# A change to a kernel

A Trainium2 kernel in raw Bass. Each change is traced through the code before it is run; then its result is given, and at the end why.

## The inputs

From the reference program:

~~~python
D_MODEL = 2048
BATCH = 1
SEQ = 256
DEPTH = 1
HEAD_DIM = 128
MIX_WIDTH = D_MODEL
NSA_HEADS = MIX_WIDTH // 2 // HEAD_DIM
NSA_KV_GROUPS = 2
NSA_HPG = NSA_HEADS // NSA_KV_GROUPS
MOBA_HEADS = MIX_WIDTH // 2 // HEAD_DIM
CMP_LEN = 32
CMP_STRIDE = 16
CMP_HIDDEN = HEAD_DIM
SEL_LEN = 64
SEL_TOPK = 16
WINDOW = 512
MOBA_BLOCK = 256
MOBA_TOPK = 3
D_FF = 4 * D_MODEL
ROPE_THETA = 10000.0
EPS = 1e-6
NSA_Q_CHUNK = 64
MOBA_Q_CHUNK = 16
NSA_Q_W = NSA_HEADS * HEAD_DIM
NSA_KV_W = NSA_KV_GROUPS * HEAD_DIM
NSA_GATE_W = 3 * NSA_HEADS
MOBA_W = MOBA_HEADS * HEAD_DIM
IN_WIDTHS = (NSA_Q_W,) + (NSA_KV_W,) * 6 + (NSA_GATE_W, MOBA_W, MOBA_W, MOBA_W)
IN_COLS = sum(IN_WIDTHS)
CHUNK = 64
Q_BLOCK = 128
SB_HEAD_DIM = 128
SB_WIDTH = D_MODEL // 4
SB_HEADS = SB_WIDTH // SB_HEAD_DIM
FOX_HEAD_DIM = 128
FOX_WIDTH = D_MODEL // 4
FOX_HEADS = FOX_WIDTH // FOX_HEAD_DIM
RWKV_HEAD_DIM = 64
RWKV_WIDTH = D_MODEL // 2
RWKV_HEADS = RWKV_WIDTH // RWKV_HEAD_DIM
DECAY_LORA = 64
def setup_inputs(seed=0):
    out = dict(first_inputs(seed))
    for name, value in second_inputs(seed + 1).items():
        if name != "x":
            out[name + "_2"] = value
    return out
def setup_inputs(seed=0):
    import zlib
    import numpy as np
    out = dict(_drawn_inputs(seed))
    spreads = {}
    factors = {'pre_norm_mix': 2.926,
     'cmp_k_pos': 8.0,
     'pre_norm_ffn': 2.689,
     'post_norm_ffn': 2.793,
     'rwkv_a0_2': 2.833,
     'rwkv_k_k_2': 47.485,
     'rwkv_ln_w_2': 2.933,
     'rwkv_ln_b_2': 32.023,
     'cmp_v_pos': 8.0}
    for name, (base, spread) in spreads.items():
        noise = np.random.default_rng([zlib.crc32(name.encode()), seed]).standard_normal(out[name].shape)
        drawn = base * np.exp(spread * noise) if base else spread * noise
        out[name] = __import__('jax').numpy.asarray(drawn.astype(out[name].dtype))
    for name, factor in factors.items():
        out[name] = (out[name] * factor).astype(out[name].dtype)
    return out
~~~

## The kernel

This version passes the check below. Parts that the changes do not touch are left out, as marked.

~~~python
from contextlib import ExitStack
import numpy as np
import concourse.bass as bass
from concourse import mybir
F32 = mybir.dt.float32
F32R = mybir.dt.float32r
ACT = mybir.ActivationFunctionType
ALU = mybir.AluOpType
AX = mybir.AxisListType
P = 128
D = 2048
T = 256
KT = D // P
TT = T // P
# ... lines 15 to 18 left out
SCALE = DH ** -0.5
NEG = -1e30
STEP_K = 4
# ... lines 22 to 28 stand in the diff
QN, KC, VC, KS, VS, KW, VW, QM, KM, VM = 0, 8, 10, 12, 14, 16, 18, 20, 28, 36
PROJ1 = 44
GATES = 3 * NSA_H
# ... lines 32 to 48 left out
class Layers:
    def __init__(self, layers):
        self.at = {}
        t = lin = ada = g = 0
        for name, kind, groups, spg in layers:
            self.at[name] = dict(kind=kind, groups=groups, spg=spg, t0=t, l0=lin, a0=ada, g0=g)
# ... lines 55 to 61 stand in the diff
                ada += n
        self.order = [x[0] for x in layers]
    def __getitem__(self, name):
        return self.at[name]
    def unroll(self, name):
        L = self.at[name]
# ... lines 68 to 92 left out
    before = same & (i[:, None] < i[None, :])
    upto = same & (i[:, None] <= i[None, :])
    levels = [(i[:, None] // (2 * b) == i[None, :] // (2 * b)) & (i[:, None] // b % 2 == 0) & (i[None, :] // b % 2 == 1)
              for b in LEVELS]
    reset = np.tile((np.arange(T) % CHUNK != 0), (P, 1))
    return np.concatenate([np.zeros((P, P)), strict, same_head, before, upto, *levels, reset], axis=1).astype(np.float32)
# ... lines 99 to 105 stand in the diff
              ("up2_0", "lin", 8, 4), ("down2_0", "lin", 4, 8), ("up2_1", "lin", 8, 4), ("down2_1", "lin", 4, 8)]
    L = Layers(layers)
    def matrix(ap):
# ... lines 109 to 115 stand in the diff
               "w_out2": (matrix(a["w_out_2"]), 0, 0), "up2_0": (w_up2, 0, 0), "up2_1": (w_up2, 0, D_FF // 2),
               "down2_0": (w_down2, 0, 0), "down2_1": (w_down2, HT, 0)}
    top = [16512]
    def at(name, shape, dt, offset):
        return nc.alloc_sbuf_tensor_at(name, shape, dt, offset=offset)
# ... lines 121 to 128 left out
    actH = new("actH", [P, KT, T], F32R)
    actL = new("actL", [P, KT, T], F32R)
    RING0 = top[0]
    raw = new("raw", [P, RAW, STEP_K, GC])
    SPLIT0 = top[0]
    wH = new("wH", [P, SPLIT, STEP_K, GC], F32R)
    wL = new("wL", [P, SPLIT, STEP_K, GC], F32R)
    ada_acc = at("ada_acc", [P, 2, 2, GC], F32, SPLIT0 + 4 * SPLIT * STEP_K * GC)
# ... lines 137 to 140 left out
    vecs = new("vecs", [P, len(VECS), KT])
    mod = new("mod", [P, 6, KT])
    b_ada = new("b_ada", [P, 6, KT])
    cvec = new("cvec", [P, KT])
    csig = new("csig", [P, KT])
    coef = new("coef", [P, 8, KT])
# ... lines 147 to 151 left out
    R0 = 229368 // 32 * 32 - 84 * 1024 - 512
    std = at("std", [P, T], F32, R0 + 83 * 1024)
# ... lines 154 to 162 left out
    x_f = at("x_f", [P, KT, T], F32, R0 + 16 * 1024)
# ... lines 164 to 170 left out
    sq = at("sq", [P, KT, T], F32, R0)
    K1 = 1024
    proj = at("proj", [P, PROJ1, T], F32, R0)
# ... lines 174 to 182 left out
    gw = at("gw", [P, KT, GATES], F32, GW0)
    gwH = at("gwH", [P, KT, GATES], F32R, GW0 + 4 * KT * GATES)
    assert GW0 + 8 * KT * GATES <= R0
    gwL = at("gwL", [P, KT, GATES], F32R, R0 + 76 * K1)
    chtok = at("chtok", [GROUPS * NCMP, 2, P], F32, R0 + 78 * K1)
    gate = at("gate", [P, TT, GATES], F32, R0 + 80 * K1)
    posk = at("posk", [P, 2, CMP_LEN], F32, R0 + 80 * K1 + 256)
    cw2 = at("cw2", [P, 2, P], F32, R0 + 80 * K1 + 512)
    chid = at("chid", [P, 2, GROUPS * NCMP], F32, R0 + 80 * K1 + 1568)
    kcT = at("kcT", [P, GROUPS * NCMP], F32, R0 + 80 * K1 + 1824)
    vc = at("vc", [NCMP, GROUPS, P], F32, R0 + 80 * K1 + 1952)
    pcmp = at("pcmp", [P, TT, 4, NCMP], F32, R0 + 74 * K1)
# ... lines 195 to 200 stand in the diff
    strict, same_head = c2[:, 0:2 * P], c2[:, 2 * P:3 * P]
    token_mask = c2[:, 3 * P:5 * P]
    level_mask = c2[:, 5 * P:(5 + len(LEVELS)) * P].rearrange("p (l n) -> p l n", l=len(LEVELS))
# ... lines 204 to 244 left out
    kk, nrm, k2, ka, rkk = d0, d1, d2, sg, d1
# ... lines 246 to 248 left out
    ps = nc.alloc_psum_tensor("ps", [P, 8, 512], F32)
    def flat(ap):
        return ap.rearrange("p a b -> p (a b)")
    def bank2(b):
        return flat(ps[:, b:b + 2, :])
    with ExitStack() as ctx:
        def sem(name):
            return ctx.enter_context(nc.semaphore(name))
        raw_in = [sem(f"raw_in{s}") for s in range(RAW)]
        wh_ready, wl_ready, step_done = sem("wh_ready"), sem("wl_ready"), sem("step_done")
        ada_sum, ada_rows, evacuated = sem("ada_sum"), sem("ada_rows"), sem("evacuated")
        consts_in, x_in, c1_in = sem("consts_in"), sem("x_in"), sem("c1_in")
        side_in = [sem(f"side_in{n}") for n in range(4)]
        csig_ready, mod_ready = sem("csig_ready"), sem("mod_ready")
        sq_ready, ssum_ready, std_ready = sem("sq_ready"), sem("ssum_ready"), sem("std_ready")
        y_ready, h_ready, act_ready, x_ready = sem("y_ready"), sem("h_ready"), sem("act_ready"), sem("x_ready")
        xT_done, xT_out = sem("xT_done"), sem("xT_out")
# ... lines 266 to 270 left out
        gw_in, gw_hi, gw_lo, gate_done, gate_ready = (sem(n) for n in ("gw_in", "gw_hi", "gw_lo", "gate_done", "gate_ready"))
# ... lines 272 to 314 left out
        def over_groups(eng, name, first, body):
# ... lines 316 to 323 left out
            elif turns:
                for r in range(U):
                    body(0, first + r)
            for r in range(n - first - turns * U):
                body(turns, first + r)
        def raw_loads(name, i, r, s):
# ... lines 330 to 335 stand in the diff
        def grp(name, i, r):
            return L[name]["g0"] + r + i * L.unroll(name)
        def done(name):
            l = L[name]
            return SPLIT + l["l0"] + l["groups"] * l["spg"]
# ... lines 341 to 350 left out
        for m in range(2):
            subs.append(("full", QM + 4 * m, [KM + 4 * m + h for h in range(4)], [4 + 4 * m + h for h in range(4)],
# ... lines 353 to 359 stand in the diff
        up_groups_before = {}
        seen_up = 0
        for name in L.order:
            if name.startswith("up"):
                up_groups_before[name] = L[name]["g0"] - seen_up
                seen_up += L[name]["groups"]
        block = ctx.enter_context(nc.Block())
        @block.sync
        def _(sp):
            sp.dma_start(cvec[:, :], a["c"]).then_inc(consts_in, 16)
            sp.dma_start(common[:, :], a["common"]).then_inc(consts_in, 16)
            sp.dma_start(vecs[:, :, :], a["vecs"]).then_inc(consts_in, 16)
            sp.dma_start(b_ada[:, :, :], a["b_ada"]).then_inc(consts_in, 16)
            sp.dma_start(x_f[:, :, :], matrix(a["x"])).then_inc(x_in, 16)
            def stream(name):
                l, U = L[name], L.unroll(name)
                w, k0, n0 = weights[name]
                def body(i, r):
                    for s in range(l["spg"]):
                        slot, _ = raw_loads(name, i, r, s)
                        if l["kind"] == "ada":
                            sp.wait_ge(ada_sum, STEP_K * (l["a0"] + r * 4 + s + 1) + i * (STEP_K * 4))
                        else:
                            sp.wait_ge(wl_ready, lin(name, i, r, s) + 1)
# ... lines 384 to 391 stand in the diff
                if l["kind"] == "ada":
                    if l["l0"]:
                        sp.wait_ge(wl_ready, RAW + l["l0"])
# ... lines 395 to 403 stand in the diff
            sp.wait_ge(roped, len(rope_pairs))
            sp.wait_ge(oL_ready, 4)
            sp.dma_start(c2[:, :], a["c2"]).then_inc(c2_in, 16)
            sp.dma_start(rwv[:, :], a["rwv"]).then_inc(c2_in, 16)
            stream("w_in2")
            sp.wait_ge(y_ready, 4 * (XB + 1))
            sp.dma_start(a["out"].rearrange("(p r) t -> p (r t)", p=P), x[:, :, :].rearrange("p a f -> p (a f)")).then_inc(x_out, 16)
            sp.wait_ge(zeroed, 1)
            with sp.Fori(0, RTURNS) as i:
                sp.wait_ge(lora_done, 1 + 3 * i)
                for part, src in ((slice(0, 64), "rwkv_w_up_2"), (slice(64, P), "rwkv_a_up_2")):
                    sp.dma_start(lw[part, 0, :], a[src][:, bass.ds(i * (RJ * P), RJ * P)]).then_inc(lw_in, 16)
                sp.dma_start(lw[:, 1, :], a["rwkv_g_up_2"][0:P, bass.ds(i * (RJ * P), RJ * P)]).then_inc(lw_in, 16)
                sp.dma_start(lw[96:P, 2, :], a["rwkv_g_up_2"][P:P + 32, bass.ds(i * (RJ * P), RJ * P)]).then_inc(lw_in, 16)
            sp.wait_ge(turn_done, RTURNS + 1)
            sp.wait_ge(x_out, 16)
            stream("gates2")
            sp.dma_start(x[:, :, :].rearrange("p a f -> p (a f)"), a["out"].rearrange("(p r) t -> p (r t)", p=P)).then_inc(x_back, 16)
            wa, wb, wc = (matrix(a[f"w_branch_{n}_2"]) for n in "abc")
            def branch_loads(i, r):
                for s, (w, k) in enumerate(((wa, 0), (wb, 0), (wc, 0), (wc, STEP_K))):
                    slot, _ = raw_loads("branch", i, r, s)
                    sp.wait_ge(wl_ready, lin("branch", i, r, s) + 1)
                    sp.dma_start(raw[:, slot, :, :], w[:, k:k + STEP_K, bass.ds(r * GC + i * (2 * GC), GC)]
                                 ).then_inc(raw_in[slot], 16)
# ... lines 429 to 431 left out
            for c in range(KT // GT):
                sp.wait_ge(outT_ready, c + 1)
                sp.dma_start(matrix(a["out"])[:, GT * c:GT * (c + 1), :], out_f[:, GT * c:GT * (c + 1), :]).then_inc(out_sem, 16)
            sp.wait_ge(out_sem, 16 * (KT // GT))
        @block.scalar
        def _(act):
# ... lines 438 to 447 stand in the diff
                i = (n - 2) // U
                evac(name, i, n - 1 - i * U)
            def layer(name, evac=None, done=0, when=1, before=None, rows=None):
                spg = L[name]["spg"]
                def body(i, r):
                    peeled = isinstance(i, int) and i == 0 and r == 0
                    for s in range(spg):
                        if not (peeled and s < done):
                            split(name, i, r, s)
                        if rows and peeled and s == min(5, spg - 1):
                            take_rows(*rows)
                        if before and peeled and s == min(1, spg - 1):
                            last_group(*before)
                        if evac and s == min(when, spg - 1) and not peeled:
                            evac(name, i, r - 1)
                over_groups(act, name, 1, body)
            def copy_to(dst, func=ACT.Copy):
                def evac(name, i, r):
                    act.wait_ge(step_done, SPLIT + lin(name, i, r, L[name]["spg"] - 1) + 1)
                    nc.scalar.activation(flat(dst[:, bass.ds(GT * r + i * (GT * L.unroll(name)), GT), :]),
                                         bank2(acc(name, r)), func).then_inc(evacuated, 1)
                return evac
# ... lines 470 to 481 left out
            def out_tokens(name, i, r):
                act.wait_ge(step_done, SPLIT + lin(name, i, r, L[name]["spg"] - 1) + 1)
                nc.scalar.activation(o[:, :, bass.ds(GC * r + i * (GC * L.unroll(name)), GC)], ps[:, acc(name, r):acc(name, r) + 2, :],
                                     ACT.Copy).then_inc(evacuated, 1)
            def token_squares(name, i, r):
                act.wait_ge(step_done, SPLIT + lin(name, i, r, L[name]["spg"] - 1) + 1)
# ... lines 488 to 491 left out
            def sum_squares(name, i, r):
                act.wait_ge(evacuated, 2 + grp(name, i, r) + 1)
# ... lines 494 to 497 left out
            def take_rows(m, dst):
                act.wait_ge(rows_done, m + 1)
                nc.scalar.activation(dst[:, :], ps[:, 4:8, :].rearrange("p a b -> p (a b)"), ACT.Copy).then_inc(rows_ready, 1)
            def root(n):
                act.wait_ge(ssum_ready, 4 * (n + 1))
                nc.scalar.activation(std[:, :], ps[:, 4, 0:T], ACT.Sqrt, bias=eps, scale=1.0 / D).then_inc(std_ready, 1)
            def pre_norm(n):
                act.wait_ge(x_in, 16)
# ... lines 506 to 513 stand in the diff
                    else:
                        for k in range(GT * c, GT * (c + 1)):
                            ins = nc.scalar.activation(actH[:, k, :], sq[:, k, :], ACT.Identity, bias=mod[:, shift, k:k + 1])
                    ins.then_inc(h_ready, 1)
# ... lines 518 to 530 left out
            act.wait_ge(consts_in, 64)
            nc.scalar.activation(csig[:, :], cvec[:, :], ACT.Sigmoid).then_inc(csig_ready, 1)
            pre_norm(0)
# ... lines 534 to 550 stand in the diff
            act.dma_start(posk[:, :, :], a["pos"]).then_inc(cmp_in, 16)
            act.dma_start(cw2[:, 0, :], a["cmp_k_w2"]).then_inc(cmp_in, 16)
            act.dma_start(cw2[:, 1, :], a["cmp_v_w2"]).then_inc(cmp_in, 16)
            for n in range(len(v_pairs)):
                act.wait_ge(vT_done, n + 1)
                nc.scalar.activation(vtok[:, 2 * n:2 * n + 2, :, :].rearrange("p a t d -> p (a t d)"),
                                     ps[:, 4 + n % 2, :], ACT.Copy).then_inc(vtok_ready, 1)
# ... lines 558 to 560 left out
            nc.scalar.activation(flat(chid[:, :, :]), ps[:, 6, 0:2 * GROUPS * NCMP], ACT.Copy).then_inc(cmp_hidT, 1)
# ... lines 562 to 566 left out
            def exps(b):
                kind = subs[b][0]
# ... lines 569 to 739 left out
            for c in range(KT // GT):
                act.wait_ge(outT_done, c + 1)
                nc.scalar.activation(flat(out_f[:, GT * c:GT * (c + 1), :]), bank2(4 + 2 * (c % 2)), ACT.Copy).then_inc(outT_ready, 1)
        @block.vector
        def _(dve):
            link = Chain(dve, dve_chain)
            dve.sem_inc(wl_ready, RAW)
            dve.sem_inc(hidL_ready, 1)
            dve.sem_inc(ada_sum, STEP_K * RAW)
            dve.sem_inc(ada_rows, 2)
# ... lines 750 to 756 stand in the diff
                                        ALU.subtract).then_inc(wl_ready, 1)
            def last_group(name, evac):
                n, U = L[name]["groups"], L.unroll(name)
                i = (n - 2) // U
                evac(name, i, n - 1 - i * U)
            def layer(name, evac=None, done=0, beside=None, before=None, rows=None, late=None):
                spg = L[name]["spg"]
                def body(i, r):
                    peeled = isinstance(i, int) and i == 0 and r == 0
                    for s in range(spg):
                        if not (peeled and s < done):
                            split(name, i, r, s)
                        if beside and not peeled:
                            beside(i, r, s)
                        if before and peeled and s == min(2, spg - 1):
                            last_group(*before)
                        if rows and peeled and s == min(3, spg - 3):
                            diagonals(*rows)
                        if evac and s == min(2, spg - 1) and not peeled:
                            evac(name, i, r - 1)
                        if late and s == spg - 1 and not peeled:
                            late(name, i, r - 1)
                over_groups(dve, name, 1, body)
# ... lines 780 to 807 left out
            def rstd(n):
                dve.wait_ge(std_ready, n + 1)
                link(nc.vector.reciprocal(std[:, :], std[:, :]))
            def tiles(c):
                return range(GT * c, GT * (c + 1))
# ... lines 813 to 828 left out
            def token_inputs(m, coefficient, shift, name):
                for c in range(KT // GT + 1):
                    if c < KT // GT:
                        dve.wait_ge(hT_done, 4 * (m - 1) + c + 1)
                        for k in tiles(c):
                            ins = nc.vector.tensor_scalar(sq[:, k, :], ps[:, 4 + k // 2 % 4, k % 2 * T:(k % 2 + 1) * T],
                                                          coef[:, coefficient, k:k + 1],
                                                          None if shift is None else mod[:, shift, k:k + 1], ALU.mult,
                                                          ALU.bypass if shift is None else ALU.add)
                        ins.then_inc(y_ready, 1)
                    if c:
                        dve.wait_ge(h_ready, 4 * m + c)
                        part = slice(GT * (c - 1), GT * c)
                        nc.vector.tensor_tensor(flat(actL[:, part, :]), flat(sq[:, part, :]),
# ... lines 843 to 867 stand in the diff
            def ada_step(g, s_, w, sums, i=0, per=0):
                for k in range(STEP_K):
                    n = s_ * STEP_K + k
                    if n < 2:
                        ins = nc.vector.tensor_scalar(sums[:, n % 2, :], w[:, k, :], csig[:, n:n + 1], None, ALU.mult)
                    else:
                        dve.wait_ge(ada_sum, STEP_K * RAW + 4 * STEP_K * g + n - 1 + i * (4 * STEP_K * per))
# ... lines 875 to 914 stand in the diff
                    ada(ada_next[0])
                    ada_next[0] += 1
            dve.wait_ge(evacuated, emptied("w_in"))
            ada_groups(ADA_BEFORE[0])
            for n, p in enumerate(rope_pairs):
# ... lines 920 to 923 left out
                nc.vector.tensor_tensor(proj[:, p:p + 2, :], rope_s[:, n % 2, :, :], rope_c[:, n % 2, :, :],
                                        ALU.add).then_inc(roped, 1)
# ... lines 926 to 961 left out
            def weights_of(b):
                kind, q, _, _, gk, _, _ = subs[b]
# ... lines 964 to 1239 left out
            for c in range(KT // GT):
                for t in range(TT):
                    part = x[:, t, GC * c:GC * (c + 1)]
                    ins = nc.vector.scalar_tensor_tensor(part, o[:, t, GC * c:GC * (c + 1)], rms[:, 0, t:t + 1], part, ALU.mult, ALU.add)
# ... lines 1244 to 1249 stand in the diff
                if n >= 2:
                    pool.wait_ge(roped, n - 1)
                nc.gpsimd.tensor_tensor(rope_c[:, n % 2, :, :], proj[:, p:p + 2, :],
# ... lines 1253 to 1302 left out
        def _(pe):
            pe.sem_inc(step_done, SPLIT)
            pe.sem_inc(evacuated, 2)
# ... lines 1306 to 1309 left out
                for k in range(GT):
                    ins = nc.tensor.matmul(ps[:, 4, 0:T], ones, src[:, k, :], start=(c == 0 and k == 0), stop=(c == 3 and k == GT - 1))
                ins.then_inc(ssum_ready, 1)
# ... lines 1313 to 1325 stand in the diff
                for j in range(GT):
                    ins = nc.tensor.transpose(ps[:, bank, j * P:(j + 1) * P], src[:, GT * c + j, t * P:(t + 1) * P], ident)
                return ins
# ... lines 1329 to 1333 left out
            def layer_t(name, xH, xL, arrives=None, rows=None):
                spg = L[name]["spg"]
                pe.wait_ge(evacuated, 2 + L[name]["g0"])
                def body(i, r):
                    pe.wait_ge(evacuated, grp(name, i, r) + 1)
                    peeled = isinstance(i, int) and i == 0 and r == 0
                    for s in range(spg):
                        if arrives and peeled:
                            pe.wait_ge(arrives[0], arrives[1] + s + 1)
                        pe.wait_ge(wl_ready, RAW + lin(name, i, r, s) + 1)
                        b = s % SPLIT
                        for k in range(STEP_K):
                            kk = s * STEP_K + k
                            for t in range(TT):
                                ts = slice(t * P, (t + 1) * P)
                                for j, (v, w) in enumerate(((xH, wH), (xH, wL), (xL, wH))):
                                    ins = nc.tensor.matmul(ps[:, acc(name, r) + t, :], v[:, kk, ts], w[:, b, k, :],
                                                           start=(kk == 0 and j == 0), stop=(kk == STEP_K * spg - 1 and j == 2),
                                                           skip_group_check=True)
                        ins.then_inc(step_done, 1)
# ... lines 1354 to 1356 left out
            def turned(m, parts):
                for c, t in parts:
                    if c >= 2:
                        pe.wait_ge(y_ready, 4 * (m + 1) + c - 1)
# ... lines 1361 to 1363 left out
                        ins = nc.tensor.transpose(ps[:, 4 + k // 2 % 4, k % 2 * T + t * P:k % 2 * T + (t + 1) * P],
                                                  z_t[:, t, k * P:(k + 1) * P], ident)
                    if t:
# ... lines 1367 to 1373 stand in the diff
                        if arrives and isinstance(i, int) and i == 0 and r == 0:
                            pe.wait_ge(arrives[0], arrives[1] + s + 1)
                        pe.wait_ge(wl_ready, RAW + lin(name, i, r, s) + 1)
                        b = s % SPLIT if spg > 1 else r % SPLIT
                        for k in range(STEP_K):
                            kk = s * STEP_K + k
                            for n in range(GT):
                                out = ps[:, acc(name, r) + n // 2, (n % 2) * T:(n % 2 + 1) * T]
                                cols = slice(n * P, (n + 1) * P)
                                for j, (w, v) in enumerate(((wH, xH), (wH, xL), (wL, xH))):
                                    ins = nc.tensor.matmul(out, w[:, b, k, cols], v[:, kk, :],
# ... lines 1385 to 1392 stand in the diff
            pe.wait_ge(consts_in, 64)
            pre_norm(0)
# ... lines 1395 to 1415 stand in the diff
                    ada_next[0] += 1
            pe.wait_ge(c1_in, 16)
            for n, p in enumerate(rope_pairs):
# ... lines 1419 to 1446 left out
            nc.tensor.matmul(ps[:, 7, 0:GROUPS * NCMP], cw2[:, 0, :], chid[:, 0, :], start=True, stop=True,
                             skip_group_check=True)
# ... lines 1449 to 1452 left out
            def score(b):
                kind, q, kt, _, _, _, _ = subs[b]
# ... lines 1455 to 1458 left out
                if kind == "cmp":
                    for t in range(TT):
                        for h in range(4):
                            c = (t * 4 + h) * NCMP
                            ins = nc.tensor.matmul(ps[:, 1, c:c + NCMP], proj[:, q + h, t * P:(t + 1) * P],
                                                   kcT[:, kt * NCMP:(kt + 1) * NCMP], start=(t == 0 and h == 0), stop=True,
                                                   skip_group_check=True)
# ... lines 1466 to 1473 left out
            def transposes(b):
                kind = subs[b][0]
# ... lines 1476 to 1493 left out
            def values(b):
                kind, _, g, vs, _, first, last = subs[b]
# ... lines 1496 to 1498 left out
                for h in range(4):
# ... lines 1500 to 1502 left out
                    else:
                        nc.tensor.matmul(out, vtok[:, vs[h], 0, :], pT0[:, h, :], start=(first and h % 2 == 0), stop=False,
                                         skip_group_check=True)
                        ins = nc.tensor.matmul(out[:, P:T], vtok[:, vs[h], 1, :], pT1[:, h, :], start=False, stop=last,
                                               skip_group_check=True)
# ... lines 1508 to 1528 left out
            def rwkv_early(i, ahead, part):
# ... lines 1530 to 1533 left out
                for j in range(RJ):
                    c, t = slice(j * P, (j + 1) * P), slice(j * T, (j + 1) * T)
                    if part == 0:
                        ins = nc.tensor.matmul(ps[:, 3, t], lw[0:64, 0, c], proj2[0:64, SPEC, :], start=(j == 0), stop=True,
                                               skip_group_check=True)
# ... lines 1539 to 1766 left out
    w, g0 = own("w_in"), QM * P
# ... lines 1768 to 1792 left out
~~~

## The check

Each version is built for the chip and then run in the instruction-level simulator with its race detector on. The run must end, and the outputs must be finite and agree with the reference within bounds. A version can fail by a data race, a semaphore race, a deadlock, NaN or inf, wrong values, a read of memory that it has not written, or a refusal by the build. The simulator fills memory that was never written with NaN and refuses most reads of bytes that still belong to an earlier tile.

## Change 1, to the kernel above

~~~diff
--- before.py
+++ after.py
@@ -22,7 +22,8 @@
 GC = 512
 GT = GC // P
 RAW, SPLIT = 4, 2
-SIDE = 10
+FRONT = 3
+SIDE = 6
 CMP_LEN, CMP_STRIDE = 32, 16
 NCMP = (T - CMP_LEN) // CMP_STRIDE + 1
 NSA_H, GROUPS = 8, 2
@@ -55,7 +56,12 @@
             assert t % RAW == 0
             n = groups * spg
             t += n * (kind != "side")
-            if kind == "lin":
+            if kind == "front":
+                t += 8 * groups
+                lin += n
+                g += spg
+                ada += 8 * groups
+            elif kind == "lin":
                 lin += n
                 g += groups
             else:
@@ -99,7 +105,7 @@
 VECS = ["pre_norm_mix", "post_norm_mix", "pre_norm_ffn", "post_norm_ffn",
         "norm_mix_pre_2", "norm_mix_post_2", "norm_mlp_pre_2", "norm_mlp_post_2"]
 def build_program(nc, a):
-    layers = [("ada_a", "ada", 8, 4), ("w_in", "lin", PROJ1 // GT, 4), ("ada_w", "side", SIDE, 4),
+    layers = [("front", "front", KT // STEP_K, FRONT), ("w_in", "lin", PROJ1 // GT - FRONT, 4), ("ada_w", "side", SIDE, 4),
               ("ada_b", "ada", 16 - SIDE, 4), ("w_o", "lin", 4, 4),
               ("up_0", "lin", 8, 4), ("down_0", "lin", 4, 8), ("up_1", "lin", 8, 4), ("down_1", "lin", 4, 8),
               ("w_in2", "lin", PROJ2 // GT, 4), ("gates2", "lin", 12, 4), ("branch", "lin", 4, 4), ("w_out2", "lin", 4, 4),
@@ -109,7 +115,7 @@
         return ap.rearrange("(k p) n -> p k n", p=P)
     w_ada, w_up, w_down = matrix(a["w_ada"]), matrix(a["w_up"]), matrix(a["w_down"])
     w_up2, w_down2 = matrix(a["w_mlp_up_2"]), matrix(a["w_mlp_down_2"])
-    weights = {"ada_a": (w_ada, 0, 0), "ada_b": (w_ada, 0, (8 + SIDE) * GC), "w_in": (matrix(a["w_in"]), 0, 0),
+    weights = {"ada_b": (w_ada, 0, (8 + SIDE) * GC), "w_in": (matrix(a["w_in"]), 0, FRONT * GC),
                "w_o": (matrix(a["w_o"]), 0, 0), "up_0": (w_up, 0, 0), "up_1": (w_up, 0, D_FF // 2),
                "down_0": (w_down, 0, 0), "down_1": (w_down, HT, 0),
                "w_in2": (matrix(a["w_in_2"]), 0, 0), "gates2": (matrix(a["w_gates_2"]), 0, 0),
@@ -195,6 +201,7 @@
     pcT = at("pcT", [NCMP, 4, T], F32, R0 + 75 * K1)
     cw1 = at("cw1", [P, 2, CMP_LEN, P], F32, ACT0)
     side = at("side", [P, 4, STEP_K, GC], F32, R0 + 44 * K1)
+    front_acc = at("front_acc", [P, 2, 2, GC], F32, R0 + 68 * K1)
     side_acc = at("side_acc", [P, 2, GC], F32, R0 + 78 * K1)
     NC2 = 5 * P + len(LEVELS) * P + T
     c2 = at("c2", [P, NC2], F32, B0)
@@ -330,6 +337,13 @@
             l, U = L[name], L.unroll(name)
             j = r * l["spg"] + s
             return j % RAW, 16 * (l["t0"] // RAW + j // RAW + 1) + i * (16 * U * l["spg"] // RAW)
+        def split_slot(name, r, s):
+            spg = L[name]["spg"]
+            return (r * spg + s) % SPLIT if spg % SPLIT else s % SPLIT
+        def front_load(c, n):
+            j = (8 + FRONT) * c + n
+            return j % RAW, 16 * (j // RAW + 1)
+        ADA_A = 2 * (KT // STEP_K)
         def lin(name, i, r, s=0):
             l, U = L[name], L.unroll(name)
             return l["l0"] + r * l["spg"] + s + i * (U * l["spg"])
@@ -353,7 +367,7 @@
                          None, True, True))
         out_of = [g for g, n in ((0, 3), (1, 3), (2, 1), (3, 1)) for _ in range(n)]
         NSUB = len(subs)
-        ADA_BEFORE, ADA_BESIDE = (1, 1), (1, 0, 1, 0, 1, 0, 1, 0)
+        ADA_BEFORE, ADA_BESIDE = (1, 1), (1, 1, 1, 1, 1, 1, 1, 1)
         assert len(ADA_BESIDE) == NSUB and sum(ADA_BEFORE + ADA_BESIDE) == 16 - SIDE
         rope_pairs = [QN, QN + 2, QN + 4, QN + 6, KC, KS, KW] + list(range(QM, VM, 2))
         v_pairs = [VS, VW] + list(range(VM, PROJ1, 2))
@@ -384,8 +398,8 @@
                         sp.dma_start(raw[:, slot, :, :],
                                      w[:, k0 + s * STEP_K:k0 + (s + 1) * STEP_K, bass.ds(n0 + r * GC + i * (U * GC), GC)]
                                      ).then_inc(raw_in[slot], 16)
-                        if name == "w_in" and not (isinstance(i, int) and r == 0):
-                            side_g = L["ada_a"]["groups"] + r - 1
+                        if name == "w_in" and not isinstance(i, int):
+                            side_g = ADA_A + r - 1
                             sp.wait_ge(ada_sum, STEP_K * (4 * side_g + s + 1) + i * (8 * STEP_K))
                             sp.dma_start(side[:, s, :, :], w_ada[:, s * STEP_K:(s + 1) * STEP_K,
                                                                  bass.ds(side_g * GC + i * (2 * GC), GC)]).then_inc(side_in[s], 16)
@@ -395,9 +409,25 @@
                 elif l["a0"]:
                     sp.wait_ge(ada_sum, STEP_K * (RAW + l["a0"]))
                 over_groups(sp, name, int(name == "w_in"), body)
-            stream("ada_a")
+            def slot_empty(c, n):
+                if n < 0:
+                    c, n = c - 1, n + 8 + FRONT
+                if c >= 0 and n < 8:
+                    sp.wait_ge(ada_sum, STEP_K * (RAW + 8 * c + n + 1))
+                elif c >= 0:
+                    sp.wait_ge(wl_ready, RAW + FRONT * c + n - 8 + 1)
+            w_in = weights["w_in"][0]
+            for c in range(KT // STEP_K):
+                for n in range(8 + FRONT):
+                    slot, _ = front_load(c, n)
+                    slot_empty(c, n - RAW)
+                    k, col = (n % 4, c + 4 * (n // 4)) if n < 8 else (c, n - 8)
+                    sp.dma_start(raw[:, slot, :, :], (w_ada if n < 8 else w_in)[:, k * STEP_K:(k + 1) * STEP_K, col * GC:(col + 1) * GC]
+                                 ).then_inc(raw_in[slot], 16)
+                if c == 0:
+                    sp.dma_start(gw[:, :, :], matrix(a["w_gate"])).then_inc(gw_in, 16)
             sp.dma_start(c1[:, :], a["c1"]).then_inc(c1_in, 16)
-            sp.dma_start(gw[:, :, :], matrix(a["w_gate"])).then_inc(gw_in, 16)
+            sp.wait_ge(ada_rows, 2 + ADA_A)
             stream("w_in")
             for name in ("ada_b", "w_o", "up_0", "down_0", "up_1", "down_1"):
                 stream(name)
@@ -438,10 +468,10 @@
             act.sem_inc(gstd_ready, 1)
             chain = Chain(act, act_chain)
             def split(name, i, r, s):
-                slot, count = raw_loads(name, i, r, s)
+                slot, count = front_load(r, 8 + s) if name == "front" else raw_loads(name, i, r, s)
                 act.wait_ge(raw_in[slot], count)
                 act.wait_ge(step_done, lin(name, i, r, s) + 1)
-                nc.scalar.activation(wH[:, s % SPLIT if L[name]["spg"] > 1 else r % SPLIT, :, :], raw[:, slot, :, :],
+                nc.scalar.activation(wH[:, split_slot(name, r, s), :, :], raw[:, slot, :, :],
                                      ACT.Copy).then_inc(wh_ready, 1)
             def last_group(name, evac):
                 n, U = L[name]["groups"], L.unroll(name)
@@ -506,8 +536,8 @@
                 for c in range(KT // GT):
                     squares(n, c, x_f, sq[:, GT * c:GT * (c + 1), :])
                 root(n)
-            def inputs_high(m, shift=None):
-                for c in range(KT // GT):
+            def inputs_high(m, shift=None, parts=range(KT // GT)):
+                for c in parts:
                     act.wait_ge(y_ready, 4 * m + c + 1)
                     if shift is None:
                         ins = nc.scalar.activation(flat(actH[:, GT * c:GT * (c + 1), :]), flat(sq[:, GT * c:GT * (c + 1), :]), ACT.Copy)
@@ -534,17 +564,25 @@
             for n in range(2 * (KT // GT)):
                 t, c = n // (KT // GT), n % (KT // GT)
                 act.wait_ge(xT_done, n + 1)
-                nc.scalar.activation(x[:, t, c * GC:(c + 1) * GC], ps[:, 5 + n % 2, :], ACT.Copy).then_inc(xT_out, 1)
-            for s in range(2):
-                split("w_in", 0, 0, s)
-            act.wait_ge(mod_ready, 1)
-            inputs_high(0, 0)
+                nc.scalar.activation(x[:, t, c * GC:(c + 1) * GC], ps[:, 5 + 2 * (n % 2), :], ACT.Copy).then_inc(xT_out, 1)
+            def front_out(n):
+                act.wait_ge(step_done, SPLIT + lin("front", 0, KT // STEP_K - 1, n) + 1)
+                nc.scalar.activation(flat(proj[:, GT * n:GT * (n + 1), :]), bank2(2 * n), ACT.Copy).then_inc(evacuated, 1)
             act.wait_ge(gw_in, 16)
             nc.scalar.activation(gwH[:, :, :], gw[:, :, :], ACT.Copy).then_inc(gw_hi, 1)
-            layer("w_in", copy_to(proj), 2)
-            last_group("w_in", copy_to(proj))
+            for c in range(KT // STEP_K):
+                inputs_high(0, 0, (c,))
+                for n in range(FRONT):
+                    split("front", 0, c, n)
+            front_out(0)
+            split("w_in", 0, 0, 0)
+            front_out(1)
+            split("w_in", 0, 0, 1)
+            front_out(2)
+            layer("w_in", copy_to(proj[:, GT * FRONT:, :]), 2)
+            last_group("w_in", copy_to(proj[:, GT * FRONT:, :]))
             act.wait_ge(gate_done, 1)
-            nc.scalar.activation(gate[:, :, :], ps[:, 5, 0:TT * GATES].rearrange("p (t g) -> p t g", t=TT),
+            nc.scalar.activation(gate[:, :, :], ps[:, 7, 0:TT * GATES].rearrange("p (t g) -> p t g", t=TT),
                                  ACT.Sigmoid).then_inc(gate_ready, 1)
             act.dma_start(cw1[:, 0, :, :], a["cmp_k_w1"].rearrange("(l d) h -> d l h", d=P)).then_inc(cmp_in, 16)
             act.dma_start(cw1[:, 1, :, :], a["cmp_v_w1"].rearrange("(l d) h -> d l h", d=P)).then_inc(cmp_in, 16)
@@ -750,7 +788,7 @@
             def split(name, i, r, s):
                 slot, _ = raw_loads(name, i, r, s)
                 l = lin(name, i, r, s)
-                b = s % SPLIT if L[name]["spg"] > 1 else r % SPLIT
+                b = split_slot(name, r, s)
                 dve.wait_ge(wh_ready, l + 1)
                 dve.wait_ge(step_done, l + 1)
                 nc.vector.tensor_tensor(wL[:, b, :, :], raw[:, slot, :, :], wH[:, b, :, :].bitcast(F32),
@@ -843,25 +881,6 @@
                                                 flat(actH[:, part, :]).bitcast(F32), ALU.subtract).then_inc(act_ready, 1)
                     if c == 1:
                         split(name, 0, 0, 1)
-            def inputs_low(n, m, coefficient, shift=None):
-                rstd(n)
-                for c in range(KT // GT + 1):
-                    if c < KT // GT:
-                        for k in tiles(c):
-                            ins = nc.vector.scalar_tensor_tensor(sq[:, k, :], x_f[:, k, :], coef[:, coefficient, k:k + 1], std[:, :],
-                                                                 ALU.mult, ALU.mult)
-                        ins.then_inc(y_ready, 1)
-                    if c:
-                        dve.wait_ge(h_ready, 4 * m + c)
-                        if shift is None:
-                            part = slice(GT * (c - 1), GT * c)
-                            ins = nc.vector.tensor_tensor(flat(actL[:, part, :]), flat(sq[:, part, :]),
-                                                          flat(actH[:, part, :]).bitcast(F32), ALU.subtract)
-                        else:
-                            for k in tiles(c - 1):
-                                ins = nc.vector.scalar_tensor_tensor(actL[:, k, :], sq[:, k, :], mod[:, shift, k:k + 1],
-                                                                     actH[:, k, :].bitcast(F32), ALU.add, ALU.subtract)
-                        ins.then_inc(act_ready, 1)
             def first_splits(name):
                 for s in range(2):
                     split(name, 0, 0, s)
@@ -875,40 +894,55 @@
                         ins = nc.vector.scalar_tensor_tensor(sums[:, n % 2, :], w[:, k, :], csig[:, n:n + 1], sums[:, n % 2, :],
                                                              ALU.mult, ALU.add)
                     ins.then_inc(ada_sum, 1)
-            def ada(g, i=0, per=0):
-                dve.wait_ge(ada_rows, g + 1 + i * per)
+            def ada(g):
+                dve.wait_ge(ada_rows, g + 1)
                 for s_ in range(4):
-                    dve.wait_ge(raw_in[s_], ada_raw(g) + i * (16 * per))
-                    ada_step(g, s_, raw[:, s_, :, :], ada_acc[:, g % 2, :, :], i, per)
+                    dve.wait_ge(raw_in[s_], ada_raw(g))
+                    ada_step(g, s_, raw[:, s_, :, :], ada_acc[:, g % 2, :, :])
             def beside_w_in(i, r, s):
-                g = L["ada_a"]["groups"] + r - 1
+                if isinstance(i, int):
+                    return
+                g = ADA_A + r - 1
                 if s == 0:
                     dve.wait_ge(ada_rows, 2 + g + i * 2)
                 dve.wait_ge(side_in[s], 16 * r + i * 32)
                 ada_step(g, s, side[:, s, :, :], side_acc, i, 2)
             def ada_raw(g):
-                n, m = L["ada_a"]["groups"], L["ada_a"]["groups"] + SIDE
-                return 16 * (L["ada_a"]["t0"] // RAW + 1 + g) if g < n else 16 * (L["ada_b"]["t0"] // RAW + 1 + g - m)
+                return 16 * (L["ada_b"]["t0"] // RAW + 1 + g - ADA_A - SIDE)
+            def front_inputs(c):
+                part = slice(GT * c, GT * (c + 1))
+                dve.wait_ge(ada_rows, 2 + 2 * (c + 1))
+                link(nc.vector.tensor_tensor(mod[:, 0:2, part], psm[:, :, part], b_ada[:, 0:2, part], ALU.add))
+                link(nc.vector.scalar_tensor_tensor(coef[:, 0, part], mod[:, 1, part], 1.0, vecs[:, 0, part], ALU.add, ALU.mult))
+                if c == 0:
+                    rstd(0)
+                for k in tiles(c):
+                    ins = nc.vector.scalar_tensor_tensor(sq[:, k, :], x_f[:, k, :], coef[:, 0, k:k + 1], std[:, :], ALU.mult, ALU.mult)
+                ins.then_inc(y_ready, 1)
+                dve.wait_ge(h_ready, c + 1)
+                for k in tiles(c):
+                    ins = nc.vector.scalar_tensor_tensor(actL[:, k, :], sq[:, k, :], mod[:, 0, k:k + 1], actH[:, k, :].bitcast(F32),
+                                                         ALU.add, ALU.subtract)
+                ins.then_inc(act_ready, 1)
             dve.wait_ge(csig_ready, 1)
             link(nc.vector.tensor_tensor(csig[:, :], csig[:, :], cvec[:, :], ALU.mult))
-            with dve.Fori(0, L["ada_a"]["groups"] // 2) as i:
-                for r in range(2):
-                    ada(r, i, 2)
-            dve.wait_ge(ada_rows, 2 + L["ada_a"]["groups"])
-            psm = ps[:, 0, 0:6 * KT].rearrange("p (j k) -> p j k", k=KT)
-            ins = nc.vector.tensor_tensor(mod[:, 0:2, :], psm[:, 0:2, :], b_ada[:, 0:2, :], ALU.add)
-            link(ins)
+            psm = ps[:, 6, 0:2 * KT].rearrange("p (j k) -> p j k", k=KT)
+            for c in range(KT // STEP_K):
+                for n in range(8):
+                    g = 2 * c + n // 4
+                    if n % 4 == 0:
+                        dve.wait_ge(ada_rows, g + 1)
+                    slot, count = front_load(c, n)
+                    dve.wait_ge(raw_in[slot], count)
+                    ada_step(g, n % 4, raw[:, slot, :, :], front_acc[:, g % 2, :, :])
+                front_inputs(c)
             dve.sem_inc(mod_ready, 1)
-            link(nc.vector.scalar_tensor_tensor(coef[:, 0, :], mod[:, 1, :], 1.0, vecs[:, 0, :], ALU.add, ALU.mult))
-            inputs_low(0, 0, 0, 0)
+            dve.wait_ge(wl_ready, RAW + L["w_in"]["l0"])
             first_splits("w_in")
-            dve.wait_ge(gw_hi, 1)
-            nc.vector.tensor_tensor(gwL[:, :, :], gw[:, :, :], gwH[:, :, :].bitcast(F32), ALU.subtract
-                                    ).then_inc(gw_lo, 1)
             layer("w_in", None, 2, beside_w_in)
-            ada_next = [L["ada_a"]["groups"] + SIDE]
-            c0, c1_ = L["ada_a"]["groups"] * GT, (L["ada_a"]["groups"] + SIDE) * GT
-            dve.wait_ge(ada_rows, 2 + L["ada_a"]["groups"] + SIDE)
+            ada_next = [ADA_A + SIDE]
+            c0, c1_ = ADA_A * GT, (ADA_A + SIDE) * GT
+            dve.wait_ge(ada_rows, 2 + ADA_A + SIDE)
             nc.vector.tensor_tensor(flat(mod[:, :, :])[:, c0:c1_], ps[:, 6, c0:c1_], flat(b_ada[:, :, :])[:, c0:c1_], ALU.add)
             def ada_groups(n):
                 for _ in range(n):
@@ -1244,6 +1278,18 @@
                 ins.then_inc(x_ready, 1)
         @block.gpsimd
         def _(pool):
+            def front_low(c, n):
+                slot, _ = front_load(c, 8 + n)
+                b, l = split_slot("front", c, n), lin("front", 0, c, n)
+                pool.wait_ge(wh_ready, l + 1)
+                pool.wait_ge(step_done, l + 1)
+                nc.gpsimd.tensor_tensor(wL[:, b, :, :], raw[:, slot, :, :], wH[:, b, :, :].bitcast(F32), ALU.subtract
+                                        ).then_inc(wl_ready, 1)
+            pool.wait_ge(gw_hi, 1)
+            nc.gpsimd.tensor_tensor(gwL[:, :, :], gw[:, :, :], gwH[:, :, :].bitcast(F32), ALU.subtract).then_inc(gw_lo, 1)
+            for c in range(KT // STEP_K):
+                for n in range(FRONT):
+                    front_low(c, n)
             pool.wait_ge(c1_in, 16)
             pool.wait_ge(evacuated, emptied("w_in"))
             for n, p in enumerate(rope_pairs):
@@ -1313,13 +1359,13 @@
             def pre_norm(n):
                 for c in range(KT // GT):
                     norm_part(n, c, sq[:, GT * c:GT * (c + 1), :])
-            def ada_total(g, i=0, per=0, sums=None, bank=0):
+            def ada_total(g, i=0, per=0, sums=None, bank=0, col=None):
                 pe.wait_ge(ada_sum, STEP_K * (RAW + 4 * (g + 1)) + i * (STEP_K * 4 * per))
                 if sums is None:
                     sums = ada_acc[:, g % 2, :, :]
                 for n in range(GT):
                     for j in range(2):
-                        ins = nc.tensor.matmul(ps[:, bank, bass.ds(n + g * GT + i * (GT * per), 1)], sums[:, j, n * P:(n + 1) * P],
+                        ins = nc.tensor.matmul(ps[:, bank, bass.ds(n + (g if col is None else col) * GT + i * (GT * per), 1)], sums[:, j, n * P:(n + 1) * P],
                                                ones[:, 0:1], start=(n == 0 and j == 0), stop=(j == 1), skip_group_check=True)
                 ins.then_inc(ada_rows, 1)
             def tokens_out(bank, src, t, c):
@@ -1367,7 +1413,8 @@
                         ins.then_inc(hT_done, 1)
             def layer(name, xH, xL, arrives=None, turn=None):
                 spg = L[name]["spg"]
-                pe.wait_ge(evacuated, 2 + L[name]["g0"])
+                if name != "w_in":
+                    pe.wait_ge(evacuated, 2 + L[name]["g0"])
                 def body(i, r):
                     pe.wait_ge(evacuated, grp(name, i, r) + 1)
                     for s in range(spg):
@@ -1385,8 +1432,8 @@
                                                            start=(kk == 0 and j == 0 and n % 2 == 0),
                                                            stop=(kk == STEP_K * spg - 1 and j == 2), skip_group_check=True)
                         ins.then_inc(step_done, 1)
-                        if name == "w_in" and not (isinstance(i, int) and r == 0) and s == 2:
-                            ada_total(L["ada_a"]["groups"] + r - 1, i, 2, side_acc, 6)
+                        if name == "w_in" and not isinstance(i, int) and s == 3:
+                            ada_total(ADA_A + r - 1, i, 2, side_acc, 6)
                         if turn is not None and isinstance(i, int) and i == 0 and r == 0 and s == 0:
                             turned(turn, ((2, 0), (2, 1), (3, 0), (3, 1)))
                 over_groups(pe, name, 1, body)
@@ -1395,21 +1442,40 @@
             for n in range(2 * (KT // GT)):
                 if n >= 2:
                     pe.wait_ge(xT_out, n - 1)
-                tokens_out(5 + n % 2, x_f, n // (KT // GT), n % (KT // GT)).then_inc(xT_done, 1)
-            with pe.Fori(0, L["ada_a"]["groups"] // 2) as i:
-                for r in range(2):
-                    ada_total(r, i, 2)
-            layer("w_in", actH, actL, (act_ready, 0))
-            pe.wait_ge(gw_lo, 1)
-            for t in range(TT):
-                for k in range(KT):
-                    for j, (v, w) in enumerate(((actH, gwH), (actL, gwH), (actH, gwL))):
-                        ins = nc.tensor.matmul(ps[:, 5, t * GATES:(t + 1) * GATES], v[:, k, t * P:(t + 1) * P], w[:, k, :],
-                                               start=(t == 0 and k == 0 and j == 0), stop=(k == KT - 1 and j == 2),
-                                               skip_group_check=True)
+                tokens_out(5 + 2 * (n % 2), x_f, n // (KT // GT), n % (KT // GT)).then_inc(xT_done, 1)
+            def gate_part(c):
+                for t in range(TT):
+                    for k in range(STEP_K * c, STEP_K * (c + 1)):
+                        for j, (v, w) in enumerate(((actH, gwH), (actL, gwH), (actH, gwL))):
+                            ins = nc.tensor.matmul(ps[:, 7, t * GATES:(t + 1) * GATES], v[:, k, t * P:(t + 1) * P], w[:, k, :],
+                                                   start=(t == 0 and k == 0 and j == 0), stop=(k == KT - 1 and j == 2),
+                                                   skip_group_check=True)
+                return ins
+            pe.wait_ge(xT_out, 2 * (KT // GT))
+            for c in range(KT // STEP_K):
+                for h in range(2):
+                    g = 2 * c + h
+                    ada_total(g, sums=front_acc[:, g % 2, :, :], bank=6, col=c + 4 * h)
+                pe.wait_ge(act_ready, c + 1)
+                for n in range(FRONT):
+                    pe.wait_ge(wl_ready, RAW + lin("front", 0, c, n) + 1)
+                    b = split_slot("front", c, n)
+                    for k in range(STEP_K):
+                        kk = c * STEP_K + k
+                        for m in range(GT):
+                            out = ps[:, 2 * n + m // 2, (m % 2) * T:(m % 2 + 1) * T]
+                            cols = slice(m * P, (m + 1) * P)
+                            for j, (w, v) in enumerate(((wH, actH), (wH, actL), (wL, actH))):
+                                ins = nc.tensor.matmul(out, w[:, b, k, cols], v[:, kk, :], start=(kk == 0 and j == 0 and m % 2 == 0),
+                                                       stop=(kk == KT - 1 and j == 2), skip_group_check=True)
+                    ins.then_inc(step_done, 1)
+                if c == 0:
+                    pe.wait_ge(gw_lo, 1)
+                ins = gate_part(c)
             ins.then_inc(gate_done, 1)
+            layer("w_in", actH, actL)
             pe.wait_ge(evacuated, emptied("w_in"))
-            ada_next = [L["ada_a"]["groups"] + SIDE]
+            ada_next = [ADA_A + SIDE]
             def ada_totals(n):
                 for _ in range(n):
                     ada_total(ada_next[0])
~~~

### Trace

1. The diff, in order.
- Constants and `Layers`: `FRONT = 3`, `SIDE = 6`, and a kind "front".
- Tables: `ada_a` becomes `front`, and `w_in` starts at column `FRONT * GC`.
- `front_acc` is placed at R0+68K. `split_slot`, `front_load` and `ADA_A` are new. `ADA_BESIDE` becomes all ones.
- sync: a hand-written 44-load loop, an earlier gw load, and a wait on `ada_rows`.
- scalar: xT banks become 5/7, `inputs_high` goes part by part, `front_out` is new, and the gate is read from bank 7.
- vector: `front_inputs` replaces `inputs_low`, psm moves to bank 6, and the gwL split goes away.
- gpsimd: writes gwL and the front wL.
- tensor: totals go to bank 6 by `col`, front matmuls use banks 0-5, the gate runs before `w_in`, and side totals run at s == 3.

2. Bookkeeping. `front` has 4 groups and spg 3, so n = 12. It gives t = 12+32 = 44 (a multiple of 4), lin = 12, g = 3, ada = 32. `w_in` then has 8 groups with l0=12, g0=3, t0=44, a0=32, and ends at t=76, lin=44, g=11. `ada_w` adds 24, so `ada_b` has a0=56 and t0=76. With two groups per trip, `w_in` is one peeled group, three trips (groups 1-6) and a remainder body(3, 1), group 7. Six looped groups match SIDE=6, and 2+8 matches 16-SIDE=10. Counts agree.

3. Raw ring. `j = (8 + FRONT) * c + n`. At c=0, n=4 the wait is `ada_sum` 4*(4+0+1)=20, which is step 0 finished (initial 16 plus 4). At c=1, n=0 the slot goes to (0, 7): 4*12=48, correct. n=1 gives (0, 8): `wl_ready` 4+0+0+1=5, the first front split. At c=3, n=10 the previous user is (3, 6), an ada step: 4*(4+24+7)=140, correct. `w_in` load 1 takes slot 1, last held by load 41, split 9. Its wait `wl_ready >= 14` means ten splits done, so split 9 is read. Load 0 takes slot 0, last held by load 40, an ada step, covered by `STEP_K * (RAW + l["a0"])`=144. No early overwrite here.

4. Can wl_ready be met by the wrong increments, since gpsimd now raises it? The initial `dve.sem_inc(wl_ready, RAW)` precedes DVE's y_ready, which scalar awaits before its first front split and wh_ready, so gpsimd follows it. DVE's later increments sit behind `dve.wait_ge(wl_ready, RAW + L["w_in"]["l0"])` = 16, all twelve gpsimd ones. Ordered both ways.

5. Weight slots. `split_slot` for spg 3 is (3c+n)%2, which is lin%2. Scalar and gpsimd wait `step_done >= l+1`; with 2 initial that means step l-2 is over. `w_in` starts at even lin 12 and uses s%2, so parity continues. PE uses the same b. gpsimd reads raw through wh_ready, hence after raw_in. The operands of the new gpsimd subtractions are all SBUF, which suits the Trainium skill's PSUM page, that GpSimd cannot touch PSUM. Closed.

6. Does front_acc collide with side? Side slot 3 spans 68K-76K, exactly front_acc. Sync waits `ada_rows >= 2 + ADA_A` = 10 before streaming `w_in`, so all eight PE totals have read it. Within front, DVE waits `ada_rows >= g+1`: g=2 needs 3, total 0 complete. side_acc at 78K-82K, gwL at 76K and std at 83K are disjoint.

7. Modulation values. At c, loads 0-3 are column block c and loads 4-7 block c+4. Totals land at columns 4c+n and 16+4c+n, which psm's j,k view reads as shift and scale for k in 4c..4c+3. `front_inputs` waits 2+2(c+1), both totals. The next PE writes to bank 6 need ada_sum increments that follow DVE's linked read, so no bank conflict. Each total's start clears bits, not data, as the Trainium skill's PSUM page states, so earlier columns stay.

8. Front cycle check. PE at c needs act_ready c+1 (DVE), then wl_ready (gpsimd), which needs wh_ready (scalar), y_ready, mod and the totals PE already issued. gw is loaded after c=0, whose sync waits need only DVE steps 0-6; DVE reaches those with the initial ada_rows 2. Scalar's wait on gw_in therefore ends. gpsimd issues gwL first, and PE waits gw_lo after the front matmuls of c=0. No cycle.

9. Banks. Front uses 0-5 after `pe.wait_ge(xT_out, 8)`, which follows scalar's reads of banks 4, 5 and 7. Per bank, start is only at kk=0, m even; the second half finds cleared bits and overwrites. Gate bank 7 starts only at t=0, k=0. front_out(0) waits 2+9+1=12, so banks 0-1 are finished. `w_in` group 0 waits evacuated 4 (two front_outs), group 1 waits 5. The definition of `acc` is left out; banks 0-3 in either parity order are covered.

10. proj over sq and x_f: front_out writes R0..12K. Its step_done depends on act_ready 4, so DVE has finished with sq and x_f; PE's transposes of x_f came earlier in its queue. Closed.

11. The gate now finishes before `w_in`. Does cw1 at ACT0 land on actH in use? Scalar issues cw1 after `last_group("w_in", ...)`, which waits 2+43+1=46, every `w_in` matmul. Closed by that line, not by gate_done.

12. Side steps: first wait 4*(32+0+1)=132 means step 28 is done, the previous group's first. DVE waits ada_rows 10, then 11. PE totals g=8 after s == 3; the next DVE group needs that total, and PE needs no further DVE step for it. The mod read after `w_in` takes columns 32:56 of bank 6 after `ada_rows` 16. ada_raw(14)=16*20, matching 44+32 loads over four slots.

13. The rope loop's banks and the PE wait behind the gate read of bank 7 are left out, as are GW0's neighbours and the remaining reads of mod. The printed lines show no conflict in them.

14. The riskiest new access is the side load into front_acc's bytes, closed by `sp.wait_ge(ada_rows, 2 + ADA_A)`; next is gpsimd's share of wl_ready, closed by DVE's wait for 16. No printed line yields a fault, so a pass is expected, with the unseen users of bank 7 as the main remaining risk.

Verdict before the run: it passes the check (chance of passing: 69 in 100).

### Result

The version passed the check. It also gave the right result on a Trainium2 chip.

## Why change 1 passed

A near version read memory that it had not written, or went out of bounds:

~~~text
RuntimeError: Attempt to read data for psum tensor ps (id: 1) accessed memory that's uninitialized
~~~

From that version to this one:

~~~diff
--- before.py
+++ after.py
@@ -565,5 +565,5 @@
                 t, c = n // (KT // GT), n % (KT // GT)
                 act.wait_ge(xT_done, n + 1)
-                nc.scalar.activation(x[:, t, c * GC:(c + 1) * GC], ps[:, 5 + n % 2, :], ACT.Copy).then_inc(xT_out, 1)
+                nc.scalar.activation(x[:, t, c * GC:(c + 1) * GC], ps[:, 5 + 2 * (n % 2), :], ACT.Copy).then_inc(xT_out, 1)
             def front_out(n):
                 act.wait_ge(step_done, SPLIT + lin("front", 0, KT // STEP_K - 1, n) + 1)
~~~

The easiest break is the two-sided move of the transposed-token banks. The tensor engine now writes `tokens_out(5 + 2 * (n % 2), ...)`: bank 5 for even n, bank 7 for odd n. The scalar engine reads `ps[:, 5 + 2 * (n % 2), :]`, the same two banks, after `act.wait_ge(xT_done, n + 1)`.

The near version differs only in that read, `ps[:, 5 + n % 2, :]`. At n = 1 the wait for `xT_done` at 2 is met, bank 7 holds the tile, and the copy reads all 512 columns of bank 6. The first printed write of bank 6, `ada_total(..., bank=6, ...)`, comes after `pe.wait_ge(xT_out, 2 * (KT // GT))`, a wait for 8. Bank 6 is therefore unwritten, as the message says: psum tensor `ps`, "uninitialized". The message does not name the instruction, but this read is the only line that differs from the passing version, and n = 1 is its first read of bank 6.

The deciding rule comes from the code and the message: a semaphore orders a read after a write but does not make the banks agree. On a chip (not run) the near version would likely put stale bank 6 data into `x` for odd n; the Trainium skill's PSUM page says nothing resets PSUM data within a process.

The trace in hindsight. The forecast was right. The one place where the near version failed got only half a check: step 1 notes "xT banks become 5/7" for the scalar engine, and step 9 takes "scalar's reads of banks 4, 5 and 7" to free them. No step sets the PE's write index beside that read. Step 14 instead calls the side load over `front_acc` the riskiest access; its closing wait, 10, recounts correctly.

Step 2's trips rest on an unroll of 2 whose definition is left out, and step 9 on `acc`, also left out. The pass settles, for the simulator, step 13's doubt about the rope loop's banks and the gate read of bank 7; the chip run gave right results too.

To carry over. When a change moves the PSUM banks of a hand-off between two engines, evaluate the bank index on both the writing and the reading side for each parity of the loop counter, since a correct semaphore wait does not show that the banks match.
